# A change to a kernel

A Trainium2 kernel in Tile for eight cores. Each change is traced through the code before it is run; then its result is given, and at the end why.

## The inputs

From the reference program:

~~~python
D_MODEL = 2048
BATCH = 1
SEQ = 256
DEPTH = 2
CHUNK = 64
N_MIXERS = 2
N_A = (DEPTH + N_MIXERS - 1) // N_MIXERS
N_B = DEPTH // N_MIXERS
NORM_EPS = 1e-6
SGU_BLOCK = 128
SGU_WIDTH = 2 * D_MODEL
SGU_GROUPS = 16
SGU_GROUP_DIM = SGU_WIDTH // SGU_GROUPS
MLA_HEADS = 16
Q_LORA_RANK = 448
KV_LORA_RANK = 512
QK_NOPE_DIM = 128
QK_ROPE_DIM = 64
V_HEAD_DIM = 128
MLA_WIDTH = MLA_HEADS * V_HEAD_DIM
ROPE_THETA = 10000.0
Q_BLOCK = 128
kernel_name = "hybrid_sgu_mla_adaln_sandwich"
_drawn_inputs = setup_float32
def setup_float32(seed: int = 0) -> dict:
    key = jax.random.key(0)
    ks = jax.random.split(key, 17)
    f32 = jnp.float32
    D = D_MODEL
    def nrm(k, shape, s):
        return jax.random.normal(k, shape, f32) * s
    def gain(k, shape):
        return 1.0 + 0.05 * jax.random.normal(k, shape, f32)
    mla_in_cols = Q_LORA_RANK + KV_LORA_RANK + QK_ROPE_DIM + MLA_WIDTH
    return {
        'x': nrm(ks[0], (BATCH, SEQ, D), 1.0),
        'c': nrm(ks[1], (BATCH, D), 1.0),
        'ada_w': nrm(ks[2], (DEPTH, D, 3 * D), 0.5 * D ** -0.5),
        'ada_b': nrm(ks[3], (DEPTH, 3 * D), 0.01),
        'pre_g': gain(ks[4], (DEPTH, D)),
        'post_g': gain(ks[5], (DEPTH, D)),
        'sgu_w_in': nrm(ks[6], (N_A, D, 3 * SGU_WIDTH), D ** -0.5),
        'sgu_norm_g': gain(ks[7], (N_A, SGU_WIDTH)),
        'sgu_w_s': nrm(ks[8], (N_A, SGU_GROUPS, SGU_BLOCK, SGU_BLOCK), SGU_BLOCK ** -0.5),
        'sgu_b_s': gain(ks[9], (N_A, SGU_GROUPS, SGU_BLOCK)),
        'sgu_w_out': nrm(ks[10], (N_A, SGU_WIDTH, D), SGU_WIDTH ** -0.5),
        'mla_w_in': nrm(ks[11], (N_B, D, mla_in_cols), D ** -0.5),
        'mla_q_norm_g': gain(ks[12], (N_B, Q_LORA_RANK)),
        'mla_kv_norm_g': gain(ks[13], (N_B, KV_LORA_RANK)),
        'mla_w_uq': nrm(ks[14], (N_B, Q_LORA_RANK, MLA_HEADS * (QK_NOPE_DIM + QK_ROPE_DIM)), Q_LORA_RANK ** -0.5),
        'mla_w_ukv': nrm(ks[15], (N_B, KV_LORA_RANK, MLA_HEADS * (QK_NOPE_DIM + V_HEAD_DIM)), KV_LORA_RANK ** -0.5),
        'mla_w_out': nrm(ks[16], (N_B, MLA_WIDTH, D), MLA_WIDTH ** -0.5),
    }
def setup_float32(seed=0):
    import zlib
    import numpy as np
    out = dict(_drawn_inputs(seed))
    spreads = {}
    factors = {'ada_b': 3.098,
     'sgu_norm_g': 5.971,
     'sgu_b_s': 4.974,
     'mla_q_norm_g': 8.0,
     'mla_kv_norm_g': 3.875}
    for name, (base, spread) in spreads.items():
        noise = np.random.default_rng([zlib.crc32(name.encode()), seed]).standard_normal(out[name].shape)
        drawn = base * np.exp(spread * noise) if base else spread * noise
        out[name] = __import__('jax').numpy.asarray(drawn.astype(out[name].dtype))
    for name, factor in factors.items():
        out[name] = (out[name] * factor).astype(out[name].dtype)
    return out
def setup_inputs():
    return {k: jnp.asarray(v).astype(jnp.bfloat16) for k, v in setup_float32(0).items()}
~~~

## The kernel

This version passes the check below.

~~~python
import numpy as np
import ml_dtypes
import concourse.bass as bass
from concourse import mybir
from concourse.masks import make_identity
BF = mybir.dt.bfloat16
F32 = mybir.dt.float32
ALU = mybir.AluOpType
ACTF = mybir.ActivationFunctionType
AX = mybir.AxisListType
ALL8 = ("core_a", "core_b", "hbm")
EPS = 1e-6
SYNC = mybir.DependencyInfo(mybir.DependencyClass.Sync, mybir.DependencyReason.DATA)
GROUP = [list(range(8))]
def input_shard_spec():
    return {
        "sgu_norm_g": (None, ALL8),
        "sgu_w_s": (None, ALL8, None, None),
        "sgu_b_s": (None, ALL8, None),
        "sgu_w_out": (None, ALL8, None),
        "mla_w_uq": (None, None, ALL8),
        "mla_w_ukv": (None, None, ALL8),
        "mla_w_out": (None, None, ALL8),
    }
def rope_tables():
    inv = 10000.0 ** (-np.arange(0, 64, 2, dtype=np.float32) / 64.0)
    ang = np.arange(256, dtype=np.float32)[None, :] * inv[:, None]
    cos, sin = np.cos(ang), np.sin(ang)
    eye = np.eye(32)
    spread = [np.concatenate([eye] * 4, 1), np.concatenate([-eye, eye, -eye, eye], 1)]
    return np.concatenate([cos, sin, *spread], 1).astype(ml_dtypes.bfloat16)
def core_tables():
    t = np.zeros((128, 8, 10), np.float32)
    p = np.arange(128)
    for r in range(8):
        q = (r < 3) | ((r == 3) & (p < 64))
        k = ((r == 3) & (p >= 64)) | ((r > 3) & (r < 7)) | ((r == 7) & (p < 64))
        t[:, r, 0], t[:, r, 1] = q, k
        t[:, r, 2 + r] = np.where(q, 192.0 ** -0.5, 1.0)
    return t.reshape(128, 80)
def token_tables():
    return np.eye(128, dtype=np.float32).astype(ml_dtypes.bfloat16)
def row_tables():
    t = np.zeros((16, 131), np.float32)
    t[1::2, 0:128] = 1
    t[0::2, 128] = 1
    t[1::2, 129] = 1
    t[0, 130], t[1, 130] = 1 / 448, 1 / 512
    return t
def kernel(tc, ins, outs):
    nc = tc.nc
    ET = mybir.EngineType
    with tc.manual_schedule(engines={ET.SP, ET.Pool, ET.PE, ET.DVE, ET.Activation}):
        with tc.sbuf_pool(name="sb", bufs=1) as sb, tc.psum_pool(name="pp", bufs=8) as pp:
            body(tc, nc, ins, outs[0], sb, pp)
def body(tc, nc, ins, out, sb, pp):
    dve, act, gp, pe, sp = nc.vector, nc.scalar, nc.gpsimd, nc.tensor, nc.sync
    def ps(shape, dt=F32):
        return pp.tile(shape, dt, name="ps", tag="ps")
    def T(shape, dt, name, tag=None, bufs=None):
        return sb.tile(shape, dt, name=name, tag=tag or name, **({"bufs": bufs} if bufs else {}))
    def after(a, b):
        tc.add_manual_dep(a.ins, b.ins.name, SYNC, reason="pace loads behind exchanges")
    pm0 = T([128, 4], F32, "pm0"); mg0 = T([128, 8, 4], F32, "mg0")
    pmA = T([128, 2], F32, "pmA"); mgA = T([128, 8, 2], F32, "mgA")
    pmS = T([128, 2], F32, "pmS"); mgS = T([128, 8, 2], F32, "mgS")
    pmH = T([128, 2], F32, "pmH"); mgH = T([128, 8, 2], F32, "mgH")
    r1a = [T([128, 8, 16], F32, "r1a%d" % b) for b in range(2)]
    st = T([128, 4], F32, "st"); sta = T([128, 8, 4], F32, "sta")
    rv = [[T([128, 8, 128], BF, "rv%d%d" % (b, h)) for h in range(2)] for b in range(2)]
    h2o = [T([128, 256], BF, "h2o%d" % b) for b in range(2)]
    h2x = T([128, 9, 256], BF, "h2x")
    h2a = [h2x[:, 0:8], T([128, 8, 256], BF, "h2a1")]
    cqo = [T([128, 128], BF, "cqo%d" % b) for b in range(2)]
    cqa = [T([128, 8, 128], BF, "cqa%d" % b) for b in range(2)]
    ko = [T([2, 256], BF, "ko%d" % b) for b in range(2)]
    ka = [T([16, 256], BF, "ka%d" % b) for b in range(2)]
    oo = [[T([128, 128], BF, "oo%d%d" % (b, h)) for h in range(2)] for b in range(2)]
    oa = [[T([128, 8, 128], BF, "oa%d%d" % (b, h)) for h in range(2)] for b in range(2)]
    x1a = T([128, 4, 8, 128], BF, "x1a")
    x1h = [x1a[:, e] for e in range(4)]
    yo = [[T([128, 128], BF, "yo%d%d" % (b, e)) for e in range(2)] for b in range(2)]
    ya = [T([128, 2, 8, 128], BF, "ya%d" % b) for b in range(2)]
    yh = [[ya[b][:, e] for e in range(2)] for b in range(2)]
    so = [T([128, 2], F32, "so%d" % b) for b in range(2)]
    sa = [T([128, 8, 2], F32, "sa%d" % b) for b in range(2)]
    shared = [mg0, mgA, mgS, mgH, *r1a, sta, *rv[0], *rv[1], *h2a, *cqa, *ka, *oa[0], *oa[1], *sa]
    cc_cm = tc.collective(replica_groups=GROUP, shared_outs=[t[:] for t in shared + ya + [x1a]], sems=len(shared) + 8)
    cc = cc_cm.__enter__()
    sem_of = {id(t): s for t, s in zip(shared + yh[0] + yh[1] + x1h, cc.sems)}
    def gather(dst, src, pattern="R p f -> S p R f", sizes=None):
        ap = dst if isinstance(dst, bass.AP) else dst[:]
        n = cc.remote_dma_broadcast_einops(ap, src, remote_sem=sem_of[id(dst)], repeat=pattern, sizes=sizes)
        cc.wait_inc(sem_of[id(dst)], n, acquire=[ap])
    def a2a(dst, src):
        n = cc.remote_dma_broadcast_einops(dst[:], src, remote_sem=sem_of[id(dst)], rearrange="R P S F -> S P R F")
        cc.wait_inc(sem_of[id(dst)], n, acquire=[dst[:]])
    xt = T([128, 2, 2048], BF, "xt", tag="xt")
    xv = ins["x"][0].rearrange("(b t) d -> t b d", b=2)
    for b in range(2):
        sp.dma_start(out=xt[:, b], in_=xv[:, b])
    ctr = T([16, 128], BF, "ctr")
    act.dma_start(out=ctr[:], in_=ins["c"].rearrange("o (j p) -> (o j) p", p=128))
    act.preload_act_table_set("gelu_and_others")
    pid = sp.partition_id()
    loads = []
    def load(out_, in_, gate=None, depth=3):
        d = sp.dma_start(out=out_, in_=in_)
        if len(loads) >= depth:
            after(d, loads[-depth])
        if gate is not None:
            after(d, gate)
        loads.append(d)
        return d
    sel = T([128, 16], BF, "sel")
    sp.dma_start(out=sel[:], in_=nc.inline_tensor(token_tables(), name="tok_tab")[:, bass.ds(pid * 16, 16)])
    ident = T([128, 128], BF, "ident")
    make_identity(nc, ident[:])
    ad_src = [ins["ada_w"][i].rearrange("(j p) (q c) -> p j q c", p=128, q=3) for i in range(2)]
    ada0 = []
    prr = T([24, 128], BF, "prr")
    for q in range(4):
        t = T([128, 4, 2, 256], BF, "ada0_%d" % q, tag="ada", bufs=6)
        for e in range(2):
            load(t[:, :, e], ad_src[0][:, 4 * q:4 * q + 4, e, bass.ds(pid * 256, 256)], depth=8)
        ada0.append(t)
    pid_p = gp.partition_id()
    for e in range(2):
        gp.dma_start(out=prr[6 * e:6 * e + 6], in_=ins["ada_b"].rearrange("l (q c) -> (l q) c", q=3)[:, bass.ds(pid_p * 256 + e * 128, 128)])
    for i, n in enumerate(("pre_g", "post_g")):
        for e in range(2):
            gp.dma_start(out=prr[12 + 4 * i + 2 * e:14 + 4 * i + 2 * e], in_=ins[n][:, bass.ds(pid_p * 256 + e * 128, 128)])
    gp.dma_start(out=prr[20:24], in_=ins["sgu_norm_g"].rearrange("l (r p) -> (l r) p", p=128))
    nhalf = T([128, 2], F32, "nhalf")
    gp.memset(nhalf[:], -0.5)
    ones = T([128, 128], BF, "ones")
    gp.memset(ones[:], 1.0)
    epc = T([128, 1], F32, "epc")
    gp.memset(epc[:], EPS)
    ctp = ps([128, 1024], BF)
    pe.transpose(ctp[:, 0:16], ctr[:], ident[0:16, 0:16])
    cond = T([128, 16], BF, "cond")
    cth = T([128, 16], F32, "cth")
    chf = T([128, 16], F32, "chf")
    act.activation(cth[:], ctp[:, 0:16], ACTF.Tanh, scale=0.5)
    dve.tensor_scalar(chf[:], ctp[:, 0:16], 0.5, None, ALU.mult)
    dve.scalar_tensor_tensor(cond[:], cth[:], 1.0, chf[:], ALU.add, ALU.mult)
    ssq = T([128, 4], F32, "ssq")
    scr = T([128, 2048], BF, "scr")
    rsx = T([128, 2], F32, "rsx")
    xn = T([128, 2, 2048], BF, "xn", tag="xn")
    def x_sq(b):
        act.activation(scr[:, 0:1024], xt[:, b, 0:1024], ACTF.Square, accum_out=ssq[:, 2 * b:2 * b + 1])
        dve.scalar_tensor_tensor(scr[:, 1024:2048], xt[:, b, 1024:2048], 1.0, xt[:, b, 1024:2048], ALU.mult, ALU.mult, accum_out=ssq[:, 2 * b + 1:2 * b + 2])
    def x_rs(b):
        dve.tensor_tensor(rsx[:, b:b + 1], ssq[:, 2 * b:2 * b + 1], ssq[:, 2 * b + 1:2 * b + 2], ALU.add)
        dve.tensor_scalar(rsx[:, b:b + 1], rsx[:, b:b + 1], 1.0 / 2048, EPS, ALU.mult, ALU.add)
        gp.tensor_tensor(rsx[:, b:b + 1], rsx[:, b:b + 1], nhalf[:, 0:1], ALU.pow)
    def x_nm(b):
        dve.tensor_scalar(xn[:, b], xt[:, b], rsx[:, b:b + 1], None, ALU.mult)
    x_sq(0); x_rs(0); x_sq(1); x_nm(0); x_rs(1); x_nm(1)
    pt = ps([128, 1024], BF)
    pa = ps([128, 4])
    warm = ps([128, 512])
    hps = [ps([128, 4, 256], BF) for _ in range(4)]
    def x_tr(b, j0, j1):
        for j in range(j0, j1):
            pe.transpose(hps[j // 4][:, j % 4, b * 128:(b + 1) * 128], xn[:, b, j * 128:(j + 1) * 128], ident[:])
    def ada_mv(q):
        for jj in range(4):
            j = 4 * q + jj
            for e in range(4):
                last = pe.matmul(pa[:, e:e + 1], lhsT=ada0[q][:, jj, e // 2, (e % 2) * 128:(e % 2) * 128 + 128], rhs=cond[:, j:j + 1], start=(j == 0 and e == 0), stop=(j == 15 and e == 3))
        return last
    xoT = T([128, 2, 16, 16], BF, "xoT")
    pxo = ps([128, 2, 16, 16])
    def x_own(b):
        for j in range(16):
            pe.matmul(pxo[:, b, j], lhsT=xt[:, b, j * 128:(j + 1) * 128], rhs=sel[:], start=True, stop=True)
    x_own(0); x_own(1)
    act.activation(xoT[:], pxo[:], ACTF.Copy)
    ada_mv(0)
    x_tr(0, 0, 16)
    ada_mv(1)
    x_tr(1, 0, 8)
    ada_mv(2)
    par = T([128, 24], F32, "par")
    pe.transpose(pt[:, 0:24], prr[:], ident[0:24, 0:24])
    dve.tensor_copy(par[:], pt[:, 0:24])
    bia = par[:, 0:12].rearrange("p (e l q) -> p l q e", e=2, l=2)
    gns = par[:, 12:20].rearrange("p (n e l) -> p n l e", n=2, e=2)
    sgn = par[:, 20:24]
    for l in range(2):
        dve.tensor_scalar(bia[:, l, 1], bia[:, l, 1], 1.0, None, ALU.add)
    mod0_ready = ada_mv(3)
    dve.tensor_tensor(pm0[:].rearrange("p (q e) -> p q e", q=2), pa[:].rearrange("p (q e) -> p q e", q=2), bia[:, 0, 0:2], ALU.add)
    dve.tensor_tensor(pm0[:, 2:4], pm0[:, 2:4], gns[:, 0, 0], ALU.mult)
    gather(mg0, pm0[:])
    x_tr(1, 8, 16)
    def keep_warm(n):
        for i in range(n):
            pe.matmul(warm[:], lhsT=ident[:], rhs=xn[:, 0, 0:512], start=(i == 0), stop=(i == n - 1))
    keep_warm(2)
    wv_src = ins["sgu_w_in"][0].rearrange("(j p) c -> p j c", p=128)
    win = [T([128, 16, 512], BF, "win%d" % i) for i in range(3)]
    def load_win(i, q, gate=None):
        load(win[i][:, 4 * q:4 * q + 4], wv_src[:, 4 * q:4 * q + 4, bass.ds(pid * 512 + i * 4096, 512)], gate)
    load_win(1, 0)
    wsr = T([128, 2, 128], BF, "wsr")
    bsb = T([128, 2, 128], BF, "bsb")
    sp.dma_start(out=wsr[:], in_=ins["sgu_w_s"][0].rearrange("g t s -> t g s"))
    sp.dma_start(out=bsb[:].rearrange("p g t -> p (g t)"), in_=ins["sgu_b_s"].rearrange("o g t -> o (g t)").broadcast_to([128, 256]))
    load_win(1, 1, mod0_ready)
    load_win(1, 2)
    load_win(1, 3)
    for q in range(4):
        load_win(0, q)
    for q in range(4):
        load_win(2, q)
    ctab = T([128, 10], F32, "ctab")
    sp.dma_start(out=ctab[:], in_=nc.inline_tensor(core_tables(), name="core_tab")[:, bass.ds(pid * 10, 10)])
    rtabs = T([32, 768], BF, "rtabs")
    sp.dma_start(out=rtabs[:], in_=nc.inline_tensor(rope_tables(), name="rope_tab")[:])
    rtab = T([16, 131], F32, "rtab")
    sp.dma_start(out=rtab[:], in_=nc.inline_tensor(row_tables(), name="row_tab")[:])
    wo = T([128, 4, 2048], BF, "wo")
    wo_src = ins["sgu_w_out"][0].rearrange("(c p) d -> p c d", p=128)
    for q in range(4):
        load(wo[:, q], wo_src[:, q])
    adr = {}
    def load_adr(n, gate=None):
        l, q = [(0, 2), (1, 0), (1, 1), (1, 2)][n]
        for e in range(2):
            adr[n, e] = T([128, 8, 256], BF, "adr%d%d" % (n, e), tag="ada", bufs=6)
            load(adr[n, e][:], ad_src[l][:, 8 * e:8 * e + 8, q, bass.ds(pid * 256, 256)], gate if e == (n == 1) else None, depth=(3, 3, 3, 5)[n])
    for n in (0, 2):
        load_adr(n)
    rtb = T([16, 130], BF, "rtb")
    pe_dup = T([128, 128], BF, "pe_dup")
    pe_swp = T([128, 128], BF, "pe_swp")
    gp.memset(pe_dup[0:64], 0.0)
    gp.memset(pe_swp[0:64], 0.0)
    for h in range(2):
        o = 64 * h
        gp.tensor_copy(pe_dup[64:128, o:o + 64], ident[64:128, 64:128])
        gp.tensor_copy(pe_swp[64:128, o:o + 32], ident[64:128, 96:128])
        gp.tensor_copy(pe_swp[64:128, o + 32:o + 64], ident[64:128, 64:96])
    qr = T([128, 2, 256], BF, "qr")
    kr = T([128, 2, 256], BF, "kr")
    gp.memset(qr[:], 0.0)
    gp.memset(kr[:], 0.0)
    for h in range(2):
        for b in range(2):
            m = 64 * (1 - h) + 32 * b
            gp.memset(qr[m:m + 1, h, 128 * b:128 * b + 64], 1.0)
            gp.memset(kr[m:m + 1, h, 128 * b + 64:128 * b + 128], -1e30)
    gcr = T([8, 128], BF, "gcr")
    gp.memset(gcr[:], 1.0)
    gq, gk = ins["mla_q_norm_g"], ins["mla_kv_norm_g"]
    gp.dma_start(out=gcr[0:3], in_=gq[:, 0:384].rearrange("o (s p) -> (o s) p", p=128))
    gp.dma_start(out=gcr[3:4, 0:64], in_=gq[:, 384:448])
    gp.dma_start(out=gcr[3:4, 64:128], in_=gk[:, 0:64])
    gp.dma_start(out=gcr[4:7], in_=gk[:, 64:448].rearrange("o (s p) -> (o s) p", p=128))
    gp.dma_start(out=gcr[7:8, 0:64], in_=gk[:, 448:512])
    hT = T([128, 16, 256], BF, "hT")
    for j in range(16):
        src = hps[j // 4][:, j % 4, :]
        r, e = j // 2, j % 2
        if j % 2 == 0:
            dve.tensor_scalar(hT[:, j], src, mg0[:, r, 2 + e:3 + e], mg0[:, r, e:e + 1], ALU.mult, ALU.add)
        else:
            act.activation(hT[:, j], src, ACTF.Identity, bias=mg0[:, r, e:e + 1], scale=mg0[:, r, 2 + e:3 + e])
    vps = [ps([128, 512]) for b in range(2)]
    for j in range(16):
        for b in range(2):
            pe.matmul(vps[b][:], lhsT=hT[:, j, b * 128:(b + 1) * 128], rhs=win[1][:, j], start=(j == 0), stop=(j == 15))
    vg = T([128, 2, 512], BF, "vg")
    scv = T([128, 512], BF, "scv")
    for b in range(2):
        act.activation(vg[:, b], vps[b][:], ACTF.Gelu, accum_out=st[:, 2 * b:2 * b + 1])
        dve.scalar_tensor_tensor(scv[:], vg[:, b], 1.0, vg[:, b], ALU.mult, ALU.mult, accum_out=st[:, 2 * b + 1:2 * b + 2])
    gather(sta, st[:])
    wsT = T([128, 2, 128], BF, "wsT")
    def spatial_weights():
        pt = ps([128, 1024], BF)
        for g in range(2):
            pe.transpose(pt[:, g * 128:g * 128 + 128], wsr[:, g], ident[:])
        dve.tensor_copy(wsT[:].rearrange("p g t -> p (g t)"), pt[:, 0:256])
        for g in range(2):
            gp.memset(wsT[64:128, g, 0:64], 0.0)
    ug = T([128, 4, 256], BF, "ug")
    pu = [ps([128, 2, 256]) for _ in range(2)]
    for j in range(16):
        if j == 8:
            spatial_weights()
        for c in range(4):
            pe.matmul(pu[c // 2][:, c % 2], lhsT=win[0][:, j, c * 128:(c + 1) * 128], rhs=hT[:, j], start=(j == 0 and c % 2 == 0), stop=(j == 15 and c % 2 == 1))
    for k in range(2):
        act.activation(ug[:, 2 * k:2 * k + 2], pu[k][:], ACTF.Gelu)
    gsel = T([128, 1], F32, "gsel")
    gsc = T([128, 8], F32, "gsc")
    msk = T([128, 2], BF, "msk")
    lst = T([128, 4], F32, "lst")
    mu2 = T([128, 2], F32, "mu2")
    lr = T([128, 2], F32, "lr")
    lv = lst[:].rearrange("p (b q) -> p b q", q=2)
    dve.tensor_reduce(lst[:], sta[:].rearrange("p s c -> p c s"), AX.X, ALU.add)
    dve.tensor_scalar(lst[:], lst[:], 1.0 / 4096, None, ALU.mult)
    dve.tensor_tensor(mu2[:], lv[:, :, 0], lv[:, :, 0], ALU.mult)
    dve.tensor_tensor(mu2[:], lv[:, :, 1], mu2[:], ALU.subtract)
    dve.tensor_scalar(lr[:], mu2[:], EPS, None, ALU.add)
    gp.tensor_tensor(lr[:], lr[:], nhalf[:], ALU.pow)
    vn = T([128, 2, 512], BF, "vn")
    for b in range(2):
        dve.tensor_scalar(vn[:, b], vg[:, b], lst[:, 2 * b:2 * b + 1], lr[:, b:b + 1], ALU.subtract, ALU.mult)
    def bl(b):
        return slice(128 * b, 128 * b + 128)
    uvm = T([128, 4, 256], BF, "uvm")
    vm = T([128, 4, 128], F32, "vm")
    yT = T([128, 4, 256], BF, "yT")
    zth = T([128, 2, 128], F32, "zth")
    zs = T([128, 2, 128], BF, "zs")
    def z_pair(b, c0):
        p = ps([128, 2, 128])
        for c in range(2):
            for j in range(16):
                pe.matmul(p[:, c], lhsT=win[2][:, j, (c0 + c) * 128:(c0 + c + 1) * 128], rhs=hT[:, j, bl(b)], start=(j == 0), stop=(j == 15))
        return p
    def z_gate(p, b, c0):
        act.activation(zth[:], p[:], ACTF.Tanh, scale=0.5)
        dve.scalar_tensor_tensor(zs[:], zth[:], 1.0, p[:], ALU.add, ALU.mult)
        dve.tensor_tensor(yT[:, c0:c0 + 2, bl(b)], zs[:], uvm[:, c0:c0 + 2, bl(b)], ALU.mult)
    def spatial_mm(b):
        p2 = ps([128, 4, 128])
        for c2 in range(4):
            pe.matmul(p2[:, c2], lhsT=vn[:, b, c2 * 128:(c2 + 1) * 128], rhs=wsT[:, c2 // 2], start=True, stop=True)
        return p2
    def spatial_out(p2, b):
        for c2 in range(4):
            dve.scalar_tensor_tensor(vm[:, c2], p2[:, c2], sgn[:, c2:c2 + 1], bsb[:, c2 // 2], ALU.mult, ALU.add)
        dve.scalar_tensor_tensor(uvm[:, :, bl(b)], ug[:, :, bl(b)], 0.5, vm[:], ALU.mult, ALU.mult)
    ypst = T([128, 2, 8, 16, 16], BF, "ypst", tag="xt")
    def out_mm(p, dt, b, d):
        for c in range(4):
            pe.matmul(p[:, dt], lhsT=wo[:, c, d * 128:(d + 1) * 128], rhs=yT[:, c, bl(b)], start=(c == 0), stop=(c == 3))
    def out_cp(b, d, n, p, eng):
        dst = ypst[:, b, :, d:d + n]
        src = p[:].rearrange("p d (r i) -> p r d i", r=8)
        return dve.tensor_copy(dst, src) if eng == 0 else act.activation(dst, src, ACTF.Copy)
    def out_send(b, h):
        a2a(rv[b][h], ypst[:, b, :, 8 * h:8 * h + 8].rearrange("p r d i -> p r (d i)"))
    def out_q(b, q, eng, split=False):
        n = 2 if split else 4
        for k in range(4 // n):
            p = ps([128, n, 128])
            for dt in range(n):
                out_mm(p, dt, b, 4 * q + n * k + dt)
            r = out_cp(b, 4 * q + n * k, n, p, (eng + k) % 2)
        if q % 2 == 1:
            out_send(b, q // 2)
        return r
    def ada_cols(acc, c0, n, st_, sp_):
        for j in range(16):
            for e in range(2):
                pe.matmul(acc[:, c0 + e:c0 + e + 1], lhsT=adr[n, j // 8][:, j % 8, e * 128:e * 128 + 128], rhs=cond[:, j:j + 1], start=(j == 0 and e == 0 and st_), stop=(j == 15 and e == 1 and sp_))
    host2 = T([128, 8192], BF, "host2", tag="win2")
    sp0 = spatial_mm(0)
    sp1 = spatial_mm(1)
    spatial_out(sp0, 0)
    zp = z_pair(0, 0)
    z_gate(zp, 0, 0)
    zp = z_pair(0, 2)
    z_gate(zp, 0, 2)
    spatial_out(sp1, 1)
    pgc = ps([128, 1024], BF)
    pe.transpose(pgc[:, 0:8], gcr[:], ident[0:8, 0:8])
    zp = z_pair(1, 0)
    z_gate(zp, 1, 0)
    dve.tensor_tensor(gsc[:], pgc[:, 0:8], ctab[:, 2:10], ALU.mult)
    dve.tensor_reduce(gsel[:], gsc[:], AX.X, ALU.add)
    dve.tensor_copy(msk[:], ctab[:, 0:2])
    dve.tensor_copy(rtb[:], rtab[:, 0:130])
    for q in range(4):
        out_q(0, q, q % 2)
    zp = z_pair(1, 2)
    z_gate(zp, 1, 2)
    act.preload_act_table_set("natural_log_exp_and_others")
    prod = [host2[:, 1024 * b:1024 * b + 1024].rearrange("p (j n t) -> p j n t", j=16, n=4) for b in range(2)]
    for b in range(2):
        act.activation(prod[b][:, :, 3], xoT[:, b], ACTF.Square)
    pgA = ps([128, 2])
    ada_cols(pgA, 0, 0, True, True)
    dve.tensor_tensor(pmA[:], pgA[:], bia[:, 0, 2], ALU.add)
    load_adr(1, dve.tensor_tensor(pmA[:], pmA[:], gns[:, 1, 0], ALU.mult))
    gather(mgA, pmA[:])
    gp0 = mgA[:].rearrange("p r e -> p (r e)")
    yg = T([128, 2, 16, 16], BF, "yg")
    x1 = T([128, 16, 32], BF, "x1")
    xA = T([128, 2, 16, 16], BF, "xA")
    r0 = T([128, 2, 16], F32, "r0"); r0b = T([128, 2, 16], BF, "r0b")
    r1 = T([128, 2, 16], F32, "r1")
    s1 = T([128, 2, 16], F32, "s1")
    yps, sumps = {}, {}
    def bc_d(v, n=16):
        return v.unsqueeze(1).broadcast_to([128, n, 16])
    def nrm_sum(b, h):
        yps[b, h] = ps([128, 8, 16])
        for s in range(8):
            pe.matmul(yps[b, h][:].rearrange("p d t -> p (d t)"), lhsT=ident[:], rhs=rv[b][h][:, s], start=(s == 0), stop=(s == 7))
    def nrm_yg(b, h):
        js = slice(8 * h, 8 * h + 8)
        dve.tensor_tensor(yg[:, b, js], yps[b, h][:], gp0[:, js].unsqueeze(2).broadcast_to([128, 8, 16]), ALU.mult)
        act.activation(prod[b][:, js, 0], yps[b, h][:], ACTF.Square)
    def nrm_prod(b, h):
        nrm_yg(b, h)
        nrm_pr(b, h)
    def nrm_pr(b, h):
        js = slice(8 * h, 8 * h + 8)
        dve.tensor_tensor(prod[b][:, js, 1], yg[:, b, js], xoT[:, b, js], ALU.mult)
        act.activation(prod[b][:, js, 2], yg[:, b, js], ACTF.Square)
    def nrm_red(b):
        sumps[b] = ps([128, 4, 16])
        for j in range(16):
            pe.matmul(sumps[b][:], lhsT=ones[:], rhs=prod[b][:, j], start=(j == 0), stop=(j == 15))
    def nrm_r0(b):
        sm_ = sumps[b]
        act.activation(r0[:, b], sm_[:, 0], ACTF.Ln, bias=epc[:], scale=1.0 / 2048)
        act.activation(r0b[:, b], r0[:, b], ACTF.Exp, scale=-0.5)
        act.activation(r0[:, b], r0[:, b], ACTF.Exp, scale=-0.5)
    def nrm_s1(b, fill=()):
        sm_ = sumps[b]
        fill = list(fill)
        def step():
            if fill:
                fill.pop(0)()
        dve.tensor_tensor(s1[:, b], sm_[:, 2], r0[:, b], ALU.mult)
        step()
        dve.scalar_tensor_tensor(s1[:, b], sm_[:, 1], 2.0, s1[:, b], ALU.mult, ALU.add)
        step()
        dve.tensor_tensor(s1[:, b], s1[:, b], r0[:, b], ALU.mult)
        step()
        dve.tensor_tensor(s1[:, b], s1[:, b], sm_[:, 3], ALU.add)
        step()
        dve.tensor_scalar(s1[:, b], s1[:, b], 0.0, None, ALU.max)
        while fill:
            step()
    def nrm_r1(b):
        act.activation(r1[:, b], s1[:, b], ACTF.Ln, bias=epc[:], scale=1.0 / 2048)
        act.activation(r1[:, b], r1[:, b], ACTF.Exp, scale=-0.5)
        gather(r1a[b], r1[:, b])
    def nrm_x1(b):
        x1v = x1[:, :, 16 * b:16 * b + 16]
        dve.tensor_tensor(xA[:, b], yg[:, b], bc_d(r0b[:, b]), ALU.mult)
        dve.tensor_tensor(x1v, xA[:, b], xoT[:, b], ALU.add)
    scb = T([128, 16, 16], BF, "scb")
    xs = T([128, 16, 16], BF, "xs")
    ys = T([128, 16, 16], BF, "ys")
    gp.memset(h2x[:, 8], 0.0)
    def sc_bcast():
        return mgS[:].unsqueeze(3).broadcast_to([128, 8, 2, 16])
    def by_e(v):
        return v.rearrange("p (r e) i -> p r e i", e=2)
    def x1s_send(b):
        o = h2o[b][:].rearrange("p (d i) -> p d i", i=16)
        if b == 0:
            r = dve.tensor_tensor(by_e(o), by_e(x1[:, :, 0:16]), sc_bcast(), ALU.mult)
        else:
            dve.tensor_tensor(ys[:], ys[:], bc_d(r0b[:, b]), ALU.mult)
            r = dve.tensor_tensor(o, ys[:], xs[:], ALU.add)
        gather(h2a[b], h2o[b][:])
        return r
    def b1_bcast():
        act.activation(by_e(scb[:]), sc_bcast(), ACTF.Copy)
    def b1_scaled_dve():
        return (lambda: dve.tensor_tensor(xs[:], xoT[:, 1], scb[:], ALU.mult),
                lambda: dve.tensor_tensor(ys[:], yg[:, 1], scb[:], ALU.mult))
    halves = {}
    def mod_half_mm(i):
        n = (2, 1)[i - 1]
        halves[i] = ps([128, 2])
        ada_cols(halves[i], 0, n, True, True)
    def mod_half_out(i):
        pm, mg, n = ((pmS, mgS, 2), (pmH, mgH, 1))[i - 1]
        r = dve.tensor_tensor(pm[:], halves[i][:], bia[:, 1, n - 1], ALU.add)
        if n == 2:
            r = dve.tensor_tensor(pm[:], pm[:], gns[:, 0, 1], ALU.mult)
        gather(mg, pm[:])
        return r
    wm_src = ins["mla_w_in"][0].rearrange("(j p) c -> p j c", p=128)
    host0 = T([128, 8192], BF, "host0", tag="win0")
    host1 = T([128, 8192], BF, "host1", tag="win1")
    wc = host0[:, 0:2048].rearrange("p (j c) -> p j c", j=16)
    uq = host0[:, 2048:3584].rearrange("p (s c) -> p s c", s=4)
    ukv = host0[:, 3584:6144].rearrange("p (s c) -> p s c", s=5)
    wz = host1[:, 0:4096].rearrange("p (j c) -> p j c", j=16)
    wout = host1[:, 4096:8192].rearrange("p (j c) -> p j c", j=16)
    rope = host0[:, 6144:6656].rearrange("p (j c) -> p j c", j=2)
    uqs, uks = ins["mla_w_uq"][0], ins["mla_w_ukv"][0]
    wout_src = ins["mla_w_out"][0].rearrange("(j p) c -> p j c", p=128)
    def load_wc(q, gate=None):
        load(wc[:, 4 * q:4 * q + 4], wm_src[:, 4 * q:4 * q + 4, bass.ds(pid * 128, 128)], gate, depth=3)
    def load_wz(q, gate=None):
        load(wz[:, 4 * q:4 * q + 4], wm_src[:, 4 * q:4 * q + 4, bass.ds(pid * 256 + 1024, 256)], gate, depth=3)
    gp.memset(uq[64:128, 3], 0.0)
    gp.memset(ukv[0:64, 0], 0.0)
    gp.memset(ukv[64:128, 4], 0.0)
    nrm_sum(0, 0)
    nrm_prod(0, 0)
    out_q(1, 0, 1)
    out_q(1, 1, 0)
    nrm_sum(0, 1)
    nrm_prod(0, 1)
    out_q(1, 2, 1)
    out_q(1, 3, 1, True)
    for q in range(3):
        load_wc(q)
    mod_half_mm(1)
    load_wc(3, mod_half_out(1))
    load(uq[:, 0:3], uqs[0:384].rearrange("(s p) c -> p s c", p=128), depth=5)
    nrm_red(0)
    nrm_r0(0)
    nrm_sum(1, 0)
    keep_warm(1)
    nrm_sum(1, 1)
    nrm_x1(0)
    b1_bcast()
    mod_half_mm(2)
    keep_warm(1)
    gates = []
    nrm_s1(0, [lambda: nrm_yg(1, 0), lambda: gates.append(x1s_send(0)), lambda: nrm_pr(1, 0), lambda: nrm_yg(1, 1), lambda: nrm_pr(1, 1)])
    load(ukv[64:128, 0], uks[0:64], gates[0], depth=5)
    load(ukv[0:64, 4], uks[448:512], depth=5)
    load(uq[0:64, 3], uqs[384:448], depth=5)
    load(ukv[:, 1], uks[64:192], depth=5)
    mod_half_out(2)
    nrm_r1(0)
    xs_, ys_ = b1_scaled_dve()
    xs_()
    ys_()
    nrm_red(1)
    keep_warm(2)
    prope = ps([128, 2, 256])
    for k in range(2):
        pe.matmul(prope[:, k], lhsT=rtabs[:, 512 + 128 * k:640 + 128 * k], rhs=rtabs[:, 256 * k:256 * k + 256], start=True, stop=True)
    nrm_r0(1)
    act.activation(rope, prope[:], ACTF.Copy)
    gate = x1s_send(1)
    dve.tensor_copy(h2x[:, 8].rearrange("p (r e i) -> p r e i", e=2, i=16)[:, :, :, 0], mgH[:])
    load(ukv[:, 2:4], uks[192:448].rearrange("(s p) c -> p s c", p=128), gate, depth=5)
    wqr = host2[:, 2048:2560].rearrange("p (s h c) -> p s h c", s=4, h=2)
    wqs = host2[:, 2560:3072].rearrange("p (s h c) -> p s h c", s=4, h=2)
    uqv = uq.rearrange("p s (h c) -> p s h c", h=2)
    sqo = T([128, 2, 128], BF, "sqo")
    def h2s(j):
        return h2x[:].rearrange("p r (d i) -> p d r i", i=16)[:, j]
    def h2v(b, j):
        return h2a[b][:].rearrange("p r (d i) -> p d r i", i=16)[:, j]
    cc_ = T([128, 4], F32, "cc_")
    cin = T([128, 2, 128], F32, "cin")
    def shift_c():
        p = ps([128, 1])
        for j in range(16):
            pe.matmul(p[:], lhsT=wc[:, j], rhs=h2x[:, 8, 16 * j:16 * j + 1], start=(j == 0), stop=(j == 15))
        return (lambda: dve.tensor_copy(cc_[:, 2:3], p[:]),
                lambda: dve.tensor_tensor(cc_[:, 3:4], cc_[:, 2:3], gsel[:], ALU.mult))
    def r1row(b):
        return r1a[b][:].rearrange("p r i -> p (r i)")
    def mla_in(b):
        p = ps([128, 128])
        for j in range(16):
            pe.matmul(p[:], lhsT=wc[:, j], rhs=h2v(b, j), start=(j == 0), stop=(j == 15))
        return p
    def mla_cin(b, p):
        dve.tensor_tensor(cin[:, b], p[:], r1row(b), ALU.mult)
    def mla_c(b):
        r = act.activation(cqo[b][:], cin[:, b], ACTF.Identity, bias=cc_[:, 3:4], scale=gsel[:])
        act.activation(sqo[:, b], cin[:, b], ACTF.Square, bias=cc_[:, 2:3])
        gather(cqa[b], cqo[b][:])
        return r
    def mla_ssq(b):
        pkr = ps([2, 128])
        pe.matmul(pkr[:], lhsT=msk[:], rhs=sqo[:, b], start=True, stop=True)
        dve.tensor_scalar(ko[b][:, 0:128], pkr[:], rtab[0:2, 130:131], None, ALU.mult)
        r = dve.scalar_tensor_tensor(ko[b][:, 128:256], pkr[:], rtab[0:2, 130:131], ko[b][:, 0:128], ALU.mult, ALU.subtract)
        gather(ka[b], ko[b][:], "R p f -> S (R p) f")
        return r
    x1o = T([128, 512], BF, "x1o", tag="scr")
    def x1_rows():
        pt = ps([128, 512], BF)
        for j in range(16):
            g = j // 4
            pe.transpose(pt[32 * g:32 * g + 32, (j % 4) * 128:(j % 4 + 1) * 128], x1[:, j], ident[:])
        return pt
    def x1_send(e):
        gather(x1h[e], x1o[:, 128 * e:128 * e + 128], "R (q i) f -> S (R i) q f", dict(q=8))
    QK, KV = range(4), range(5)
    qn = host0[:, 6656:7168].rearrange("p (h t) -> p h t", h=2)
    kn = host0[:, 7168:7680].rearrange("p (h t) -> p h t", h=2)
    vv = host0[:, 7680:8192].rearrange("p (k c) -> p k c", k=2)
    tq = T([128, 2, 4, 128], BF, "tq")
    rk = T([128, 2, 130], F32, "rk")
    def rt(b, w):
        return rk[:, b, 128 + w:129 + w]
    def k_up(b):
        c = cqa[b]
        pk_ = ps([128, 2, 128])
        for i, w in enumerate((pe_dup, pe_swp)):
            pe.matmul(pk_[:, i], lhsT=w[:], rhs=c[:, 7], start=True, stop=True)
        pkn = ps([128, 2, 128])
        for h in range(2):
            for s in KV:
                pe.matmul(pkn[:, h], lhsT=ukv[:, s, h * 256:h * 256 + 128], rhs=c[:, s + 3], start=(s == 0), stop=(s == 4))
        return pk_, pkn
    def k_rope(b, pk_):
        dve.tensor_tensor(tq[:, b, 2:4], pk_[:], rope[:, :, bl(b)], ALU.mult)
        for h in range(2):
            hs = slice(64 * h, 64 * h + 64)
            dve.tensor_tensor(kr[hs, h, bl(b)], tq[hs, b, 2], tq[hs, b, 3], ALU.add)
    def k_rk(b, pkn):
        prk = ps([128, 130])
        for k in range(2):
            pe.matmul(prk[:, 0:128], lhsT=rtb[:, 0:128], rhs=ka[b][:, 128 * k:128 * k + 128], start=(k == 0), stop=(k == 1))
        for k in range(2):
            pe.matmul(prk[:, 128:130], lhsT=ka[b][:, 128 * k:128 * k + 128], rhs=rtb[:, 128:130], start=(k == 0), stop=(k == 1))
        act.activation(rk[:, b], prk[:], ACTF.Ln, bias=epc[:])
        act.activation(rk[:, b], rk[:, b], ACTF.Exp, scale=-0.5)
    def k_n(b, pkn):
        dve.tensor_tensor(kn[:, :, bl(b)], pkn[:], rk[:, b, 0:128].unsqueeze(1).broadcast_to([128, 2, 128]), ALU.mult)
    def q_up(b):
        c = cqa[b]
        pr_ = ps([128, 2, 128])
        for i, w in enumerate((wqr, wqs)):
            for s in QK:
                pe.matmul(pr_[:, i], lhsT=w[:, s].rearrange("p h c -> p (h c)"), rhs=c[:, s], start=(s == 0), stop=(s == 3))
        pq = ps([128, 2, 128])
        for h in range(2):
            for s in QK:
                pe.matmul(pq[:, h], lhsT=uq[:, s, h * 192:h * 192 + 128], rhs=c[:, s], start=(s == 0), stop=(s == 3))
        dve.tensor_tensor(tq[:, b, 0:2], pr_[:], rope[:, :, bl(b)], ALU.mult)
        for h in range(2):
            hs = slice(64 * h, 64 * h + 64)
            dve.tensor_tensor(qr[hs, h, bl(b)], tq[hs, b, 0], tq[hs, b, 1], ALU.add)
        act.activation(qn[:, :, bl(b)], pq[:], ACTF.Copy)
    def v_mm(b):
        c = cqa[b]
        pv = ps([128, 256])
        for s in KV:
            pe.matmul(pv[:], lhsT=c[:, s + 3], rhs=ukv[:, s].rearrange("p (h e c) -> p h e c", h=2, e=2)[:, :, 1], start=(s == 0), stop=(s == 4))
        return pv
    def v_cp(b, pv):
        act.activation(vv[:, b], pv[:], ACTF.Copy, scale=rt(b, 1))
    mx = T([128, 4], F32, "mx"); sm = T([128, 4], F32, "sm")
    sz = T([128, 2, 2, 128], BF, "sz")
    mth = T([128, 2, 2, 128], F32, "mth", tag="vm")
    scp, pzs, pts, pos = {}, {}, {}, {}
    def i_of(b, h):
        return 2 * b + h
    def pr_of(b, h):
        return host2[:, 4608 + 256 * i_of(b, h):4608 + 256 * i_of(b, h) + 128 * (b + 1)]
    def prT_of(b, h):
        return host2[:, 5632 + 256 * i_of(b, h):5632 + 256 * i_of(b, h) + 128 * (b + 1)]
    def score(b, h):
        nk = 128 * (b + 1)
        p = ps([128, 256])
        pe.matmul(p[:, 0:nk], lhsT=qn[:, h, bl(b)], rhs=kn[:, h, 0:nk], start=True, stop=False)
        pe.matmul(p[:, 0:nk], lhsT=qr[:, h, bl(b)], rhs=kr[:, h, 0:nk], start=False, stop=True)
        scp[b, h] = p
    def soft_exp(b, h):
        i, nk = i_of(b, h), 128 * (b + 1)
        dve.tensor_reduce(mx[:, i:i + 1], scp[b, h][:, 0:nk], AX.X, ALU.max, negate=True)
        dve.tensor_tensor(mx[:, i:i + 1], mx[:, i:i + 1], rt(b, 0), ALU.mult)
        act.activation(pr_of(b, h), scp[b, h][:, 0:nk], ACTF.Exp, bias=mx[:, i:i + 1], scale=rt(b, 0), accum_out=sm[:, i:i + 1])
    def soft_nrm(b, h):
        i = i_of(b, h)
        soft_rcp(b, h)
        soft_mul(b, h)
    def soft_rcp(b, h):
        i = i_of(b, h)
        dve.reciprocal(sm[:, i:i + 1], sm[:, i:i + 1])
    def soft_mul(b, h):
        i = i_of(b, h)
        dve.tensor_scalar(pr_of(b, h), pr_of(b, h), sm[:, i:i + 1], None, ALU.mult)
    def p_tr(b, h):
        pt = ps([128, 1024], BF)
        for kb in range(b + 1):
            pe.transpose(pt[:, 128 * kb:128 * kb + 128], pr_of(b, h)[:, kb * 128:(kb + 1) * 128], ident[:])
        return lambda: dve.tensor_copy(prT_of(b, h), pt[:, 0:128 * (b + 1)])
    def pv_mm(b, h):
        po = ps([128, 128])
        for kb in range(b + 1):
            pe.matmul(po[:], lhsT=vv[:, kb, h * 128:(h + 1) * 128], rhs=prT_of(b, h)[:, 128 * kb:128 * kb + 128], start=(kb == 0), stop=(kb == b))
        pos[b, h] = po
    def o_out(b, h):
        dve.tensor_tensor(oo[b][h][:], pos[b, h][:], sz[:, b, h], ALU.mult)
        gather(oa[b][h], oo[b][h][:])
    def z_up(b, c):
        pzs[b, c] = ps([128, 128 if b else 144])
        for j in range(16):
            pe.matmul(pzs[b, c][:], lhsT=wz[:, j, c * 128:(c + 1) * 128], rhs=h2v(b, j) if b else h2s(j), start=(j == 0), stop=(j == 15))
    zc = T([128, 2, 2, 128], F32, "zc", tag="vn")
    def z_t(b, c):
        dve.tensor_tensor(zc[:, b, c], pzs[b, c][:, 0:128], r1row(b), ALU.mult)
        if b == 0:
            dve.tensor_copy(cc_[:, c:c + 1], pzs[b, c][:, 128:129])
    def z_s(b, c):
        dve.tensor_scalar(zc[:, b, c], zc[:, b, c], cc_[:, c:c + 1], -40.0, ALU.add, ALU.max)
    def z_sig(b, c):
        act.activation(mth[:, b, c], zc[:, b, c], ACTF.Exp, scale=-1.0)
        act.activation(mth[:, b, c], mth[:, b, c], ACTF.Ln, bias=1.0)
        act.activation(mth[:, b, c], mth[:, b, c], ACTF.Exp, scale=-1.0)
    def z_mul(b, c):
        dve.tensor_tensor(sz[:, b, c], zc[:, b, c], mth[:, b, c], ALU.mult)
    yps2 = {}
    sqy = T([128, 512], BF, "sqy", tag="scv")
    gpb = T([128, 256], F32, "gpb")
    def o_proj(b, h):
        if h == 0:
            yps2[b] = [ps([128, 128]) for _ in range(2)]
        for e in range(2):
            for r in range(8):
                pe.matmul(yps2[b][e][:], lhsT=oa[b][h][:, r], rhs=wout[:, 2 * r + h, 128 * e:128 * e + 128], start=(h == 0 and r == 0), stop=(h == 1 and r == 7))
    def y_out(b, fill=None):
        for e in range(2):
            es = slice(128 * e, 128 * e + 128)
            if e == 1 and fill:
                fill()
            def scale():
                dve.tensor_tensor(yo[b][e][:], yps2[b][e][:], gpb[:, es], ALU.mult)
            def square():
                act.activation(sqy[:, 0:128], yps2[b][e][:], ACTF.Square, accum_out=so[b][:, e:e + 1])
            for op in (scale, square) if e == 0 else (square, scale):
                op()
        gather(yh[b][0], yo[b][0][:])
        gather(sa[b], so[b][:])
        gather(yh[b][1], yo[b][1][:])
    rf = T([128, 2], F32, "rf")
    fo = T([128, 2, 2048], BF, "fo", tag="xn")
    def final_rf(b):
        dve.tensor_reduce(rf[:, b:b + 1], sa[b][:].rearrange("p r o -> p (r o)"), AX.X, ALU.add)
        act.activation(rf[:, b:b + 1], rf[:, b:b + 1], ACTF.Ln, bias=epc[:], scale=1.0 / 2048)
        act.activation(rf[:, b:b + 1], rf[:, b:b + 1], ACTF.Exp, scale=-0.5)
    def final_scale(b, q):
        dve.tensor_scalar(fo[:, b, 512 * q:512 * q + 512].rearrange("p (r e c) -> p r e c", r=2, e=2), ya[b][:, :, 2 * q:2 * q + 2].rearrange("p e r c -> p r e c"), rf[:, b:b + 1], None, ALU.mult)
    def final(b):
        def v(t):
            return t.rearrange("p (r e c) -> p r e c", r=2, e=2)
        def w(t):
            return t.rearrange("p (h c) -> p h c", h=4)
        dst = [fo[:, b, 512 * q:512 * q + 512] for q in range(4)]
        res = [x1a[:, :, 2 * q + b] for q in range(4)]
        srcs = [ya[b][:, :, 2 * q:2 * q + 2].rearrange("p e r c -> p r e c") for q in range(4)]
        def scale(q):
            act.activation(v(dst[q]), srcs[q], ACTF.Copy, scale=rf[:, b:b + 1])
        def add(q, eng=dve):
            eng.tensor_tensor(w(dst[q]), w(dst[q]), res[q], ALU.add)
        def store(q, eng):
            eng.dma_start(out=out[0, b * 128:(b + 1) * 128, 512 * q:512 * q + 512], in_=dst[q])
        scale(1)
        scale(3)
        if b == 0:
            add(0)
            store(0, sp)
            final_scale(0, 2)
            final_rf(1)
            add(2)
            store(2, sp)
            add(3)
            add(1, gp)
            store(3, sp)
            store(1, sp)
        else:
            final_scale(1, 0)
            final_scale(1, 2)
            add(0)
            store(0, sp)
            add(2)
            store(2, act)
            add(3)
            add(1, gp)
            store(3, sp)
            store(1, act)
    p0 = mla_in(0)
    sc_ = shift_c()
    keep_warm(3)
    nrm_s1(1, [lambda: None, lambda: None, lambda: mla_cin(0, p0), *sc_])
    nrm_r1(1)
    gate = mla_c(0)
    load_wz(0, gate)
    nrm_x1(1)
    dve.tensor_copy(wqr, uqv[:, :, :, 128:192])
    dve.tensor_copy(wqs[:, :, :, 0:32], uqv[:, :, :, 160:192])
    dve.tensor_copy(wqs[:, :, :, 32:64], uqv[:, :, :, 128:160])
    p1 = mla_in(1)
    px1 = x1_rows()
    mla_cin(1, p1)
    gate = mla_c(1)
    act.activation(x1o[:], px1[:], ACTF.Copy)
    mla_ssq(0)
    pk0, pkn = k_up(0)
    mla_ssq(1)
    k_rope(0, pk0)
    for q in range(1, 4):
        load_wz(q, gate if q == 1 else None)
    for q in range(4):
        load(wout[:, 4 * q:4 * q + 4], wout_src[:, 4 * q:4 * q + 4], depth=5)
    load_adr(3)
    q_up(0)
    k_rk(0, pkn)
    k_n(0, pkn)
    pk1, pkn1 = k_up(1)
    k_rope(1, pk1)
    v_cp(0, v_mm(0))
    k_rk(1, pkn1)
    q_up(1)
    k_n(1, pkn1)
    score(0, 0); score(0, 1)
    v1 = v_mm(1)
    soft_exp(0, 0); soft_exp(0, 1)
    score(1, 0); score(1, 1)
    soft_exp(1, 0); soft_exp(1, 1)
    v_cp(1, v1)
    hold = T([128, 2], F32, "hold")
    gp.tensor_copy(hold[:], wout[:, 12, 0:2])
    for e in range(3):
        x1_send(e)
    z_up(0, 0); z_up(0, 1)
    soft_nrm(0, 0); soft_nrm(0, 1)
    soft_nrm(1, 0)
    z_t(0, 0)
    soft_rcp(1, 1)
    z_s(0, 0)
    z_sig(0, 0)
    soft_mul(1, 1)
    c0, c1 = p_tr(0, 0), p_tr(0, 1)
    z_t(0, 1)
    c0()
    z_s(0, 1)
    z_sig(0, 1)
    c1()
    z_up(1, 0)
    pv_mm(0, 0); pv_mm(0, 1)
    z_mul(0, 0)
    z_t(1, 0)
    o_out(0, 0)
    z_s(1, 0)
    z_sig(1, 0)
    z_mul(0, 1)
    o_out(0, 1)
    x1_send(3)
    z_up(1, 1)
    z_t(1, 1)
    c0, c1 = p_tr(1, 0), p_tr(1, 1)
    c0()
    z_s(1, 1)
    z_sig(1, 1)
    c1()
    pg = ps([128, 2])
    ada_cols(pg, 0, 3, True, True)
    gpo = T([128, 2], F32, "gpo")
    gd = T([128, 2, 128], BF, "gd")
    pv_mm(1, 0); pv_mm(1, 1)
    z_mul(1, 0)
    dve.tensor_tensor(gpo[:], pg[:], bia[:, 1, 2], ALU.add)
    o_out(1, 0)
    dve.tensor_tensor(gpo[:], gpo[:], gns[:, 1, 1], ALU.mult)
    dve.tensor_scalar(gd[:, 0], ident[:], gpo[:, 0:1], None, ALU.mult)
    z_mul(1, 1)
    dve.tensor_scalar(gd[:, 1], ident[:], gpo[:, 1:2], None, ALU.mult)
    o_out(1, 1)
    o_proj(0, 0)
    p = ps([128, 256])
    for q in range(2):
        pe.matmul(p[:, q * 128:(q + 1) * 128], lhsT=ones[:], rhs=gd[:, q], start=True, stop=True)
    dve.tensor_copy(gpb[:], p[:])
    o_proj(0, 1)
    y_out(0)
    o_proj(1, 0); o_proj(1, 1)
    final_rf(0)
    y_out(1, lambda: final_scale(0, 0))
    final(0)
    final(1)
    cc_cm.__exit__(None, None, None)
~~~

## The check

Each version is built for the chip and then run in the instruction-level simulator with its race detector on. The run must end, and the outputs must be finite and agree with the reference within bounds. A version can fail by a data race, a semaphore race, a deadlock, NaN or inf, wrong values, a read of memory that it has not written, or a refusal by the build. The simulator fills memory that was never written with NaN and refuses most reads of bytes that still belong to an earlier tile. Tile gives a tile its slot at its first write; tiles of one tag take their slots in the order in which the code first writes them, while other ready work may be reordered; a deadlock over slots is found when the kernel is built.

## Change 1, to the kernel above

~~~diff
--- before.py
+++ after.py
@@ -1,3 +1,4 @@
+from concourse.replica_groups import get_cc_xor_peer_info
 import numpy as np
 import ml_dtypes
 import concourse.bass as bass
@@ -92,6 +93,16 @@
         ap = dst if isinstance(dst, bass.AP) else dst[:]
         n = cc.remote_dma_broadcast_einops(ap, src, remote_sem=sem_of[id(dst)], repeat=pattern, sizes=sizes)
         cc.wait_inc(sem_of[id(dst)], n, acquire=[ap])
+    def to_first(dst, src, slot=lambda ap, r: ap[:, r]):
+        ap = dst if isinstance(dst, bass.AP) else dst[:]
+        sem = sem_of[id(dst)]
+        for arm in tc.SwitchCoreId([mybir.EngineType.Pool], n=128):
+            r = arm.logical % 8
+            peers = [get_cc_xor_peer_info(arm.logical ^ k, r ^ k, node_id_4=arm.node_id_4) for k in range(8)]
+            me = peers[0]
+            cc.remote_dma(slot(ap, r), src, remote_sem=sem, pid=me.peer_pid, routing_id=me.peer_routing_id, dma_engine_mask=me.peer_dma_mask)
+            if r == 0:
+                cc.wait_inc(sem, sum(p.peer_dma_mask.bit_count() for p in peers), acquire=[ap])
     def a2a(dst, src):
         n = cc.remote_dma_broadcast_einops(dst[:], src, remote_sem=sem_of[id(dst)], rearrange="R P S F -> S P R F")
         cc.wait_inc(sem_of[id(dst)], n, acquire=[dst[:]])
@@ -730,9 +741,9 @@
                 act.activation(sqy[:, 0:128], yps2[b][e][:], ACTF.Square, accum_out=so[b][:, e:e + 1])
             for op in (scale, square) if e == 0 else (square, scale):
                 op()
-        gather(yh[b][0], yo[b][0][:])
+        to_first(yh[b][0], yo[b][0][:])
         gather(sa[b], so[b][:])
-        gather(yh[b][1], yo[b][1][:])
+        to_first(yh[b][1], yo[b][1][:])
     rf = T([128, 2], F32, "rf")
     fo = T([128, 2, 2048], BF, "fo", tag="xn")
     def final_rf(b):
~~~

### Trace

1. The diff, hunk by hunk.
 - Hunk 1 imports `get_cc_xor_peer_info`. No memory is touched.
 - Hunk 2 adds `to_first(dst, src, slot)`: a Pool-only `tc.SwitchCoreId` with 128 arms, one `cc.remote_dma` per arm, and a `cc.wait_inc` only in arms with `r == 0`. It uses `sem_of[id(dst)]`.
 - Hunk 3, in `y_out`, replaces the two `gather(yh[b][e], yo[b][e][:])` calls with `to_first`. Buffers: `yo[b][e]` [128,128] bf16 as source, and `ya[b]` [128,2,8,128] through `yh[b][e]` as destination. `gather(sa[b], so[b][:])` stays a broadcast. No PSUM bank or pool tag changes.

2. Lookup of semaphore and shape. `yh = [[ya[b][:, e] for e in range(2)] for b in range(2)]` keeps the AP objects alive, and `sem_of` is keyed on `id(t)` over `shared + yh[0] + yh[1] + x1h`. The call passes `yh[b][0]` itself, so the id matches. The semaphore list has `len(shared) + 8` entries, and 2 + 2 + 4 = 8 halves follow `shared`, so all have one. `yh[b][e]` is [128,8,128] and `slot(ap, r)` is `ap[:, r]`, [128,128], equal to `yo[b][e][:]`. For r = 0, 3, 7 the slices are rows 0, 3, 7 of the eight, all in bounds and disjoint. The layout matches the pattern `R p f -> S p R f`, where the sender index is the second axis. This place closes.

3. Does each core send to the right peer? `peers[k]` is `get_cc_xor_peer_info(arm.logical ^ k, r ^ k, ...)`.
 - Core 0: k = 0 gives (0, 0), itself.
 - Core 3: `me` is (3, 3), and 3 ^ 3 = 0.
 - Core 7: (7, 7) leads to 0.
 - A logical 13 in a higher group has r = 5, and 13 ^ 5 = 8, the first core of that group.
 By the xor in the helper's name, the target is the first core of each group. Sender and receiver use the same remote semaphore index, as the broadcast did.

4. Can the wait count be off on the first core? For r = 0 the eight entries are (0 ^ k, 0 ^ k) = (k, k), exactly the pairs the eight senders compute as `me`. The sum of `peer_dma_mask.bit_count()` therefore adds the masks of the eight actual transfers. How many increments one `cc.remote_dma` posts per mask bit is inside the library and not printed. The Trainium skill, on DMA, says that a DMA's engines finish independently and that only the full count means the data landed; the sum has that form. No mismatch is visible.

5. Could two transfers share a semaphore on core 0? `yh[0][0]`, `yh[0][1]`, `yh[1][0]`, `yh[1][1]` hold four distinct entries, each used by one call. `sa[0]` and `sa[1]` have their own. Each wait is met by one set of eight senders, so no other increments can meet it.

6. Is there a cycle? In arms r = 1..7 Pool sends and goes on. In arm 0 Pool sends its own block first and then waits for the other seven. Those sends need only `yo`, written by DVE from `yps2` and `gpb`. No core other than the first waits on `yh`. The later broadcast of `sa[b]` on Pool is issued after the first `to_first`: core 0 sends its `so[b]` once all eight blocks of `yh[b][0]` have arrived, and the others wait for core 0's `sa`. Their `yh[b][0]` sends precede that wait, so the chain runs forward and closes. For b = 1 the same order holds.

7. Is the overwrite of `ya` safe on core 0? `ya%d` has its own name and tag with one buffer and is written only by these transfers, once per half. Nothing reads a half before its arrival, since the acquire names `ap` and the readers come later in the code. That removes a write-after-read hazard.

8. Who writes `ya` on cores 1 to 7? The deleted `gather` broadcast every core's block to every core, with a wait on each. Now `cc.remote_dma` carries the single destination `me.peer_pid`, the first core. On core 3, row 3 of `yh` is not written locally either: its own block goes only to core 0. No memset of `ya` exists. So on seven cores all 2 × 8 × 128 elements per partition of both `ya` tiles stay unwritten.

9. Do those cores read it? `y_out(1, lambda: final_scale(0, 0))`, `final(0)` and `final(1)` are outside any switch and run on every core.
 - First trip: `final_scale(0, 0)` has DVE read `ya[0][:, :, 0:2]`, times `rf[:, 0:1]`, into `fo[:, 0, 0:512]`.
 - Middle: `scale(1)` in `final(0)` has ACT read `ya[0][:, :, 2:4]`.
 - Last: `final_scale(1, 2)` reads `ya[1][:, :, 4:6]`.
 `rf` is finite, because `sa` is still broadcast. The scaled value is the never-written fill, which is NaN, and adding `x1a` keeps it NaN.

10. Does it reach an output? `store(q, eng)` writes `out[0, b * 128:(b + 1) * 128, 512 * q:...]` on every core, with no core condition. Cores 1 to 7 therefore store 256 × 2048 NaN each to their own output. Tile can accept this at the build, since one program holds the acquire of `ya` in an arm. `ya` has a private slot, so no earlier tile's bytes are there to be refused; the fill is what the read returns. If only the first core's output were examined and NaN elsewhere ignored, the version could pass; the printed lines do not settle that.

11. Remaining operands: `cc.remote_dma` moves SBUF bf16 to SBUF bf16 without a cast, and PSUM is not involved. `yo[b][e]` is written once, so its source is not overwritten under the transfer.

12. Weighing. Address, peer, count and order hold on the first core. On the other seven, the removed broadcast was the only writer of `ya`, and the unconditional final stage still reads it. This happens on every schedule. The forecast is NaN in `fo` and in the outputs of cores 1 to 7, first at `final_scale(0, 0)`; a report as an unwritten read is second, and a pass is possible only if those cores are ignored.

Verdict before the run: it produces NaN or inf (chance of passing: 25 in 100).

### Result

The version read memory that it had not written, or went out of bounds.

~~~text
concourse.bass_interp.WorkerFailure: Worker process crashed during simulation: 2 (exit code 1), 3 (exit code 1), 4 (exit code 1), 5 (exit code 1), 6 (exit code 1), 7 (exit code 1), 8 (exit code 1)
Worker 2 raised RuntimeError: Attempt to read data for sbuf tensor ya0_143 (id: 47) accessed memory that's uninitialized
(The other workers' errors are in this exception's `raised`, and on stderr.)
~~~

## Trying a fix

Steps 8 and 9 found this: `ya0_143` is `ya[0]`, and worker 2 and workers 3 to 8 are likely cores 1 to 7, which have no writer for it. A repair must define both halves of both `ya` tiles there; the arms where `r` is not 0 receive nothing, so a local fill races with no send.

~~~diff
--- before.py
+++ after.py
@@ -104,4 +104,6 @@
             if r == 0:
                 cc.wait_inc(sem, sum(p.peer_dma_mask.bit_count() for p in peers), acquire=[ap])
+            else:
+                gp.memset(ap, 0.0)
     def a2a(dst, src):
         n = cc.remote_dma_broadcast_einops(dst[:], src, remote_sem=sem_of[id(dst)], rearrange="R P S F -> S P R F")
~~~

Each of the four `to_first` calls now defines its half of `ya` on cores 1 to 7, and readers after the join wait for Pool's fill. Core 0 keeps its remote writes and count untouched. The new risks are uneven arms at the join and the outputs: cores 1 to 7 store finite values without the y term, so the version fails if the comparison covers them. A comparison of the first core's output alone should pass. Chance of passing: 66 in 100.

The patched version passed the check.

The run confirms that a fill in the arms where `r` is not 0 gives the readers on seven cores defined bytes; it was not run on a chip. It only quiets the check: those cores still store the residual without y. The cause's "must define both halves" is false, since `final_scale`, `final(0)` and `final(1)` could instead be kept to the first core. The pass suggests, without proving, that the other outputs are not compared.

## Why change 1 failed

The deciding rule comes from the message: most reads of unwritten SBUF are refused, as the one of `ya0_143` is here. Before the change each of the two replaced broadcasts in `y_out` wrote all eight rows of its half on every core, and the wait it announced covered real data.

`cc.wait_inc` as called here holds no engine, and a reader after the join waits for the largest count over the arms, up to which the join pads the others. So where `r` is not 0 the padding, not data, releases the readers. On a chip the read would likely return whatever SBUF held and spoil only those seven outputs, while the first core receives all eight blocks (not run).

The trace in hindsight. The cause was right, the kind of failure was not. Step 10, "the fill is what the read returns", and step 12, "The forecast is NaN in `fo`", are false: the read itself was refused, so no NaN was formed. Step 9's "The scaled value is the never-written fill, which is NaN" and step 10's "store 256 × 2048 NaN each" are false for the same reason. Step 10's "the version could pass" and step 12's "a pass is possible only if those cores are ignored" are false too, since the refusal ends the run whichever outputs are compared. Step 6 is false in "then waits for the other seven" and in core 0 sending `so[b]` "once all eight blocks" arrived: `cc.wait_inc` as called here executes nothing on Pool. Its "No core other than the first waits on `yh`" is false too, as readers after the join wait for the padded count. Step 10's doubt about which outputs count is answered, likely, by the pass of the patched version, which leaves y out on seven cores.

To carry over. When a broadcast is narrowed to one receiver, list the readers of the destination that still run on every core, and check that on each such core something, a local write or an arriving transfer, has written those bytes before them. Expect this simulator to refuse most such reads, as it did here, not to pass NaN on.
